# A change to a kernel

A Trainium2 kernel in raw Bass. Each change is traced through the code before it is run; then its result is given, and at the end why.

## The inputs

From the reference program:

~~~python
D_MODEL = 1024
BATCH = 1
SEQ = 512
DEPTH = 1
ATT_HEADS = 8
ATT_KV_HEADS = 2
ATT_HEAD_DIM = 128
ATT_GROUP = ATT_HEADS // ATT_KV_HEADS
ROPE_THETA = 500000.0
ROPE_FRACTION = 4
IDX_HEADS = 4
IDX_DIM = 64
TOPK_MAX = 256
Q_BLOCK = 128
SSM_EXPAND = 2
SSM_D_INNER = SSM_EXPAND * D_MODEL
SSM_HEAD_DIM = 64
SSM_HEADS = SSM_D_INNER // SSM_HEAD_DIM
SSM_GROUPS = 4
SSM_STATE = 128
SSM_CONV = 4
SSM_CHUNK = 128
N_BRANCHES = 2
EPS = 1e-6
ATT_Q_DIM = ATT_HEADS * ATT_HEAD_DIM
ATT_KV_DIM = ATT_KV_HEADS * ATT_HEAD_DIM
ATT_ROT_DIM = ATT_HEAD_DIM // ROPE_FRACTION
IDX_ROT_DIM = IDX_DIM // ROPE_FRACTION
SSM_CONV_DIM = SSM_D_INNER + 2 * SSM_GROUPS * SSM_STATE
IN_SPLITS = (ATT_Q_DIM, ATT_KV_DIM, ATT_KV_DIM, ATT_Q_DIM, IDX_HEADS * IDX_DIM, IDX_DIM, IDX_HEADS,
             SSM_D_INNER, SSM_CONV_DIM, SSM_HEADS, N_BRANCHES * D_MODEL)
IN_DIM = sum(IN_SPLITS)
CHUNK = 64
ATTN_HEAD_DIM = 64
ATTN_WIDTH = D_MODEL // 2
ATTN_HEADS = ATTN_WIDTH // ATTN_HEAD_DIM
def setup_inputs(seed=0):
    out = dict(first_inputs(seed))
    for name, value in second_inputs(seed + 1).items():
        if name != "x":
            out[name + "_2"] = value
    return out
def setup_inputs(seed=0):
    import zlib
    import numpy as np
    out = dict(_drawn_inputs(seed))
    spreads = {}
    factors = {'ada_b': 5.642,
     'q_norm_g': 8.0,
     'k_norm_g': 8.0,
     'idx_k_ln_g': 8.0,
     'idx_k_ln_b': 8.0,
     'conv_b': 8.0,
     'd_skip': 4.357,
     'ssm_norm_g': 2.681,
     'norm1_gain_2': 7.149,
     'attn_q_gain_2': 8.0,
     'attn_k_gain_2': 8.0,
     'attn_out_gain_2': 64.0,
     'dn_a_log_2': 3.39,
     'dn_out_gain_2': 22.613,
     'norm2_gain_2': 38.056,
     'peer_query_gain_2': 36.248,
     'attn_rel_bias_2': 4.335}
    for name, (base, spread) in spreads.items():
        noise = np.random.default_rng([zlib.crc32(name.encode()), seed]).standard_normal(out[name].shape)
        drawn = base * np.exp(spread * noise) if base else spread * noise
        out[name] = jnp.asarray(drawn.astype(out[name].dtype))
    for name, factor in factors.items():
        out[name] = (out[name] * factor).astype(out[name].dtype)
    return out
~~~

## The kernel

This version passes the check below. Parts that the changes do not touch are left out, as marked.

~~~python
import math
from contextlib import ExitStack
import concourse.bass as bass
from concourse import mybir
import numpy as np
F32 = mybir.dt.float32
I32 = mybir.dt.int32
U32 = mybir.dt.uint32
ALU = mybir.AluOpType
ACT = mybir.ActivationFunctionType
AX = mybir.AxisListType.X
P = 128
D = 1024
KD = D // P
T = 512
NT = T // P
H2, HT = T // 2, NT // 2
EPS = 1e-6
NEG = -1.0e30
SLOTS = 3
# ... lines 21 to 29 left out
BH, BD = 8, 64
DH, CH = 4, 64
# ... lines 32 to 45 left out
    at, out = 0, {}
# ... lines 47 to 51 left out
    def cut(name, c0, n, k0=0):
# ... lines 53 to 74 left out
class Signal:
    def __init__(self, ctx, nc, name):
        self.sem = ctx.enter_context(nc.semaphore(name))
        self.n = 0
def post(eng, ins, sig):
    ins.then_inc(sig.sem, 1)
    sig.n += 1
    eng.wait_ge(sig.sem, sig.n)
# ... lines 83 to 85 left out
        self.nc, self.ctx, self.dram, self.out = nc, ctx, dram, out
# ... lines 87 to 90 left out
        self.xT = sb("xT", [P, KD, T])
        self.hT = sb("hT", [P, KD, T])
        self.mod1 = sb("mod1", [P, 24])
        self.mod2 = sb("mod2", [P, 48])
        self.gate2 = sb("gate2", [P, D])
        self.ring = [sb(f"ring{i}", [P, KD, 512]) for i in range(SLOTS)]
        self.bank = [ctx.enter_context(nc.psum_tensor(f"bank{i}", [P, 512], F32)) for i in range(8)]
        self.vstep = Signal(ctx, nc, "vector_step")
        self.astep = Signal(ctx, nc, "scalar_step")
        self.gstep = Signal(ctx, nc, "gpsimd_step")
        self.loaded = [ctx.enter_context(nc.semaphore(f"weights_loaded{i}")) for i in range(SLOTS)]
        self.used = Signal(ctx, nc, "weights_used")
# ... lines 103 to 106 left out
        self.chunks = self.weight_chunks()
# ... lines 108 to 110 left out
    def const(self, name, n=None, p=P):
        at, w = CONST_AT[name]
        return self.consts[0:p, at:at + (n or w)]
    def col(self, name, i=0, n=1, p=P):
        at, _ = COL_AT[name]
        return self.cols[0:p, at + i:at + i + n]
    def row(self, name, p=P):
        at, w = ROW_AT[name]
# ... lines 119 to 121 left out
        at, out = 0, []
        for name, c, k0, n in WEIGHT_CHUNKS:
# ... lines 124 to 126 left out
    def stream(self, sp, last, ahead=SLOTS):
        upto = min(len(self.chunks), last + ahead)
        for g in range(self.issued, upto):
            if g >= SLOTS:
                sp.wait_ge(self.used.sem, g - SLOTS + 1)
            n = self.chunks[g][4]
            sp.dma_start(self.ring[g % SLOTS][:, :, 0:n], self.chunks[g][3]).then_inc(self.loaded[g % SLOTS], 16)
        self.issued = max(self.issued, upto)
    def take(self, pe, g):
        pe.wait_ge(self.loaded[g % SLOTS], 16 * (g // SLOTS + 1))
        return self.ring[g % SLOTS]
# ... lines 138 to 145 left out
        self.alone = len(self.gs[0])
        self.row_in = k.ctx.enter_context(k.nc.semaphore("mod_row_copied"))
        self.turned = k.ctx.enter_context(k.nc.semaphore("mod_row_turned"))
# ... lines 149 to 158 left out
        for kk in range(KD):
# ... lines 160 to 208 left out
        turned = ctx.enter_context(nc.semaphore("x_turned"))
        x_copied = ctx.enter_context(nc.semaphore("x_columns_copied"))
# ... lines 211 to 214 left out
        rooted = Signal(ctx, nc, "norm1_rooted")
# ... lines 216 to 288 left out
def norm_stage(k, name, gain, mod, shift, scale, tok, width):
    nc = k.nc
    act_squares, pool_scales = (1, 3, 5, 7), (2, 4, 7)
    with ExitStack() as ctx:
        sq = ctx.enter_context(nc.sbuf_tensor(f"{name}_squares", [P, KD, width], F32))
        rstd = ctx.enter_context(nc.sbuf_tensor(f"{name}_rstd", [P, width], F32))
        gs = ctx.enter_context(nc.sbuf_tensor(f"{name}_gain", [P, KD], F32))
# ... lines 296 to 298 left out
        rooted = Signal(ctx, nc, f"{name}_rooted")
        inverted = Signal(ctx, nc, f"{name}_rstd_ready")
# ... lines 301 to 346 left out
    def __init__(self, k, ctx, name, plan, banks=range(8), ring=None, width=T):
        self.k, self.banks, self.plan, self.width = k, list(banks), plan, width
        self.ring = k if ring is None else ring
        self.done = ctx.enter_context(k.nc.semaphore(f"{name}_product"))
        self.freed = Signal(ctx, k.nc, f"{name}_freed")
        self.made = self.taken = self.n_blocks = 0
# ... lines 353 to 380 left out
        ring = self.ring
# ... lines 382 to 408 left out
        sem, value = self.there[self.taken]
# ... lines 410 to 412 left out
def columns(gs, rhs):
    return [("columns", (g,), rhs, None) for g in gs]
def token_rows(gs, lhs):
    return [("rows", (g,), lhs, None) for g in gs]
def find(k, name, c0, n, k0=0):
# ... lines 418 to 472 left out
        rooted = Signal(ctx, nc, "head_roots")
        ready = Signal(ctx, nc, "rows_rotated")
        turned = ctx.enter_context(nc.semaphore("rows_turned"))
# ... lines 476 to 587 left out
        first = len(m.gs[0])
# ... lines 589 to 684 left out
def attention_stage(k, t):
    nc = k.nc
    scale = float(P) ** -0.5
    with ExitStack() as ctx:
# ... lines 689 to 701 left out
        copied = Signal(ctx, nc, "probsT_copied")
# ... lines 703 to 767 left out
        def _(act):
            def exps(h):
                for i in range(NT):
# ... lines 771 to 774 left out
                    post(act, act.activation(s[:, h % 2, s_at[i]:s_at[i] + w], s[:, h % 2, s_at[i]:s_at[i] + w], ACT.Exp,
                                             bias=top[:, h % 2, i:i + 1], accum_out=den[:, h % 2, i:i + 1]), exped)
# ... lines 777 to 811 left out
        t.merged = k.merged
# ... lines 813 to 825 left out
def ssm_projection_stage(k, t):
    nc = k.nc
    with ExitStack() as ctx:
# ... lines 829 to 859 left out
        def _(act):
# ... lines 861 to 867 left out
            for j in range(24):
                sem, value = pj.there[j + 1]
                act.wait_ge(sem, value)
                post(act, act.activation(t.xbcT[:, j, :], k.bank[(j + 1) % 8][:], ACT.Identity,
                                         bias=k.col("conv_b", j), scale=k.col("conv_w", 3 * 24 + j)), first_tap)
# ... lines 873 to 911 left out
def ssd_stage(k, t):
    nc = k.nc
    HG = SH // SG
    with ExitStack() as ctx:
# ... lines 916 to 932 left out
        ss = sb("group_squares", [P, 2])
# ... lines 934 to 939 left out
        turned = ctx.enter_context(nc.semaphore("unit_turned"))
# ... lines 941 to 953 left out
        rooted = Signal(ctx, nc, "unit_root")
        normed = Signal(ctx, nc, "unit_rstd_diagonal")
        back = ctx.enter_context(nc.semaphore("unit_turned_back"))
        stored = Signal(ctx, nc, "unit_stored")
# ... lines 958 to 963 left out
        def z_there(n):
            g, c = units[n]
            return (k.used.sem, z_chunks[g] + 1) if c == NT - 1 else (z_made, n + 1 - g)
# ... lines 967 to 981 left out
        def _(pe):
# ... lines 983 to 993 left out
            def front(n):
# ... lines 995 to 1001 left out
                pe.matmul(k.bank[1][:, P:2 * P], t.xbcT[:, 16 + g, cs], t.xbcT[:, 20 + g, cs],
                          start=True, stop=True).then_inc(turned, 1)
# ... lines 1004 to 1019 left out
            def turn_back(n):
                pe.wait_ge(normed.sem, n + 1)
                if n > 0:
                    pe.wait_ge(stored.sem, n)
# ... lines 1024 to 1046 left out
        def _(act):
# ... lines 1048 to 1054 left out
            def front(n):
                act.wait_ge(turned, n + 1)
# ... lines 1057 to 1102 left out
        def _(dve):
# ... lines 1104 to 1139 left out
            def norm(n):
                dve.wait_ge(rooted.sem, n + 1)
                if n > 1:
                    dve.wait_ge(back, n - 1)
                post(dve, dve.tensor_scalar(diag[:, n % 2, :], k.const("ident"), ss[:, n % 2:n % 2 + 1], None,
                                            ALU.mult), normed)
# ... lines 1146 to 1186 left out
def ssm_out_stage(k, t):
    nc = k.nc
    with ExitStack() as ctx:
        sig = ctx.enter_context(nc.sbuf_tensor("ssm_gate", [P, 8, H2], F32))
        term = ctx.enter_context(nc.sbuf_tensor("ssm_term", [P, H2], F32))
        first = slice(0, H2)
# ... lines 1193 to 1200 left out
        merged = Signal(ctx, nc, "branches_merged")
# ... lines 1202 to 1206 left out
        def _(sp):
            sp.dma_start(k.kept_y, t.xbcT[:, 0:16, H2:T]).then_inc(kept, 16)
            sp.dma_start(k.kept_merged, k.merged[:, :, H2:T]).then_inc(kept, 16)
# ... lines 1210 to 1212 left out
        def _(pe):
            def mod_columns(n):
# ... lines 1215 to 1219 left out
                last.then_inc(k.used.sem, 1)
# ... lines 1221 to 1224 left out
            pe.wait_ge(merged.sem, 8)
# ... lines 1226 to 1234 left out
        def _(dve):
            def mod_sums(n):
                g = m.later[n]
                w = k.take(dve, g)
                if n > 1:
                    dve.wait_ge(k.used.sem, m.later[n - 2] + 1)
# ... lines 1241 to 1248 left out
            dve.wait_ge(pj.freed.sem, 8)
# ... lines 1250 to 1262 left out
            dve.wait_ge(k.used.sem, m.later[-1] + 1)
            made = 4 * len(m.later)
# ... lines 1265 to 1277 left out
class Stage:
    def __init__(self, ticks, **programs):
        self.ticks, self.programs = ticks, programs
def alone(k, stage):
    def run(name, eng):
        if name in stage.programs:
            for _ in stage.programs[name](eng):
                pass
    with k.nc.Block() as block:
        @block.sync
        def _(sp):
            run("sync", sp)
        @block.tensor
        def _(pe):
            run("tensor", pe)
        @block.scalar
        def _(act):
            run("scalar", act)
# ... lines 1296 to 1301 stand in the diff
        yield base
        if n > 0:
            eng.wait_ge(left, engines * n)
        if name in stage.programs:
            for tick in stage.programs[name](eng):
                yield base + tick
        eng.sem_inc(left, 1)
        base += stage.ticks
class Woven:
    def __init__(self, program):
        self.program = program
        self.at = next(program, None)
    def upto(self, tick):
        while self.at is not None and self.at <= tick:
            self.at = next(self.program, None)
def beside(k, ctx, **lines):
    ends = {name: ctx.enter_context(k.nc.semaphore(f"{name}_left")) for name in lines}
    def run(name, eng):
        running = []
        for line, stages in lines.items():
            used = set(sum((list(stage.programs) for stage in stages), []))
            if name in used:
                running.append(Woven(chain(stages, name, eng, ends[line], len(used))))
        live = [w for w in running if w.at is not None]
        while live:
            first = min(live, key=lambda w: w.at)
            first.upto(first.at)
            live = [w for w in running if w.at is not None]
# ... lines 1330 to 1342 left out
class SmallRing:
    def __init__(self, k, ctx, name, wanted, slots, parts):
        self.slots, self.depth = slots, KD // parts
        self.chunks = []
        for g in wanted:
            label, c, k0, source, n = k.chunks[g]
            for low in range(0, KD, self.depth):
                self.chunks.append((label, c, k0, source[:, low:low + self.depth, :], n))
        self.loaded = [ctx.enter_context(k.nc.semaphore(f"{name}_loaded{i}")) for i in range(len(slots))]
        self.used = Signal(ctx, k.nc, f"{name}_used")
        self.issued = 0
    def stream(self, sp, last):
        for g in range(self.issued, min(len(self.chunks), last + 1)):
            n = len(self.slots)
            if g >= n:
                sp.wait_ge(self.used.sem, g - n + 1)
            sp.dma_start(self.slots[g % n][:, :, 0:self.chunks[g][4]], self.chunks[g][3]).then_inc(self.loaded[g % n], 16)
            self.issued = g + 1
    def take(self, pe, g):
        n = len(self.slots)
        pe.wait_ge(self.loaded[g % n], 16 * (g // n + 1))
        return self.slots[g % n]
class Half:
    def __init__(self, k, t, h):
        self.h = h
        self.tiles = (HT * h, HT * h + 1)
        self.tok = slice(H2 * h, H2 * (h + 1))
        self.bank = k.bank if h == 0 else k.bank[2:]
        a = t.arena
        def view(at, *dims, p=P):
            return cut(a, at, *dims, p=p)
        if h == 0:
            self.oa, self.zb, self.dT = view(14848, HT, 512), view(13824, HT, 512), view(10752, 12, H2)
            self.s, self.pT = view(15872, 2, 384), view(16640, 2, 384)
# ... lines 1377 to 1383 stand in the diff
            self.osq, self.junk = view(23040, HT, 512), view(24064, HT, 512)
            self.h_row = view(18944, HT, D)
            ring = [k.hT[:, b, self.tok] for b in range(4)] + [k.xT[:, b, self.tok] for b in range(4, 8)]
            self.queries = ring + ring
            self.qsq = view(23040, 4, H2)
            self.scores = [view(14848, 2048), view(16896, 2048)]
        else:
            self.oa, self.zb, self.dT = view(7168, HT, 512), view(8192, HT, 512), view(4096, 12, H2)
            self.s, self.pT = view(20992, 2, 896), view(22784, 2, 896)
            own = 20992
# ... lines 1394 to 1407 left out
        self.ob = view(own, HT, 512)
        self.at = view(own + 1024, HT, DH, P)
# ... lines 1410 to 1434 left out
def second_gates_stage(k, t, hf, ctx, ring, ba, banks, at, load=None):
# ... lines 1436 to 1442 left out
    stored = ctx.enter_context(nc.semaphore(f"rel_bias_stored_{tag}"))
# ... lines 1444 to 1449 left out
    def sync(sp):
        yield 0
        if hf.h == 1:
            sp.wait_ge(ring.used.sem, ba + 1)
            load(sp)
            return
        sp.dma_start(rb[:, 127:384], d["rel_bias_reversed"]).then_inc(bias_in, 16)
        yield 2
        sp.wait_ge(padded.sem, 1)
        rel = t.rel_scratch
        sp.dma_start(rel, rb[:]).then_inc(stored, 16)
        sp.wait_ge(stored, 16)
        near = bass.AP(tensor=rel.tensor, offset=0, ap=[[1, P], [384, BH], [1, 256]])
        sp.dma_start(t.near[:], near).then_inc(t.near_in, 16)
    def tensor(pe):
        yield 0
        w = ring.take(pe, ba)
        for kk in range(KD):
# ... lines 1468 to 1470 left out
        last.then_inc(ring.used.sem, 1)
        ring.used.n += 1
    def scalar(act):
        yield 1
        act.wait_ge(ring.used.sem, ba + 1)
# ... lines 1476 to 1512 left out
    return Stage(8, tensor=tensor, vector=vector, scalar=scalar, sync=sync)
def late_ssm_out_stage(k, t, hf, ctx, ring, load, span):
    nc = k.nc
    hT = k.hT[:, :, hf.tok]
    yT, merged = cut(t.arena, 3072, 16, H2), cut(t.arena, 7168, KD, H2)
    at, _ = ROW_AT["gate2_b"]
    sig = k.rows[:, at:at + 4 * H2].rearrange("p (j t) -> p j t", j=4)
    inputs_in = ctx.enter_context(nc.semaphore("second_half_inputs_in"))
    made = [ctx.enter_context(nc.semaphore(f"late_ssm_product{b}")) for b in range(2)]
# ... lines 1522 to 1529 left out
    def ready(n, b):
        before = sum(len(gs) for _, _, gs in groups[:n])
        last = 4 * (before + len(groups[n][2]) - 1) + 2 * b + 2
# ... lines 1533 to 1535 left out
    def sync(sp):
        yield 0
        sp.dma_start(yT, k.kept_y).then_inc(inputs_in, 16)
        sp.dma_start(merged, k.kept_merged).then_inc(inputs_in, 16)
        load(sp)
    def tensor(pe):
        step = 0
        for n, (kind, c, gs) in enumerate(groups):
            fixed = {"gate": hT, "branch": yT, "out": merged}[kind]
            for which, g in enumerate(gs):
                for i in range(4):
# ... lines 1547 to 1567 left out
                    if i == 3:
                        last.then_inc(ring.used.sem, 1)
                        ring.used.n += 1
                    elif i == 1 and which == len(gs) - 1:
                        last.then_inc(made[0], 1)
    def there(n, b):
        return (made[0], n + 1) if b == 0 else (ring.used.sem, groups[n][2][-1] + 1)
# ... lines 1575 to 1610 left out
def half_projection_stage(k, t, hf, ctx, ring, jobs, load, span):
# ... lines 1612 to 1622 left out
    rooted = Signal(ctx, nc, f"band_roots_{tag}")
# ... lines 1624 to 1626 left out
    turned = ctx.enter_context(nc.semaphore(f"band_rows_turned_{tag}"))
# ... lines 1628 to 1631 left out
    def sync(sp):
        yield 0
        load(sp)
    def tensor(pe):
        for n, _ in enumerate(pj.blocks(pe, grain=grain)):
            yield n * span // n_steps
        if hf.h == 1:
            for n in range(4):
                if n % 2 == 0:
                    yield span + 3 + 2 * n
                if n == 0:
                    pe.wait_ge(scaled.sem, 2)
                    pe.wait_ge(pj.freed.sem, len(pj.ends))
# ... lines 1645 to 1652 left out
                last.then_inc(turned, 1)
    def scalar(act):
# ... lines 1655 to 1686 left out
        if hf.h == 1:
            silu(0, 12)
            for n in range(4):
                yield span + 5 + n // 2 * 4
                act.wait_ge(turned, n + 1)
                dst = (t.qaT, t.kaT)[n // 2][:, 2 * (n % 2):2 * (n % 2) + 2, hf.tok]
                post(act, act.activation(dst, k.bank[6 + n % 2][:].rearrange("p (a t) -> p a t", a=2), ACT.Copy,
                                         scale=k.col(("attn_q_gain_2", "attn_k_gain_2")[n // 2])), turned_in)
    def vector(dve):
# ... lines 1696 to 1702 left out
        for w, x in enumerate((q_rows, k_rows)):
            yield after(HT * w + HT - 1) + 1
            dve.wait_ge(pj.freed.sem, HT * (w + 1))
# ... lines 1706 to 1710 left out
        at = after(3 * HT - 1) + 1
        yield at
        dve.wait_ge(rooted.sem, 1)
# ... lines 1714 to 1719 left out
        for j in range(12):
            yield max(after(3 * HT + j) + 1, at + 3)
            dve.wait_ge(pj.freed.sem, 3 * HT + j + 1)
# ... lines 1723 to 1728 left out
def band_setup_stage(k, t, hf, ctx):
    nc = k.nc
    turned = ctx.enter_context(nc.semaphore("band_turned"))
# ... lines 1732 to 1753 left out
    def scalar(act):
        yield 1
        for n in range(4):
            act.wait_ge(turned, n + 1)
            dst = (t.qaT, t.kaT)[n // 2][:, 2 * (n % 2):2 * (n % 2) + 2, hf.tok]
            post(act, act.activation(dst, k.bank[n][:].rearrange("p (a t) -> p a t", a=2), ACT.Copy,
                                     scale=k.col(("attn_q_gain_2", "attn_k_gain_2")[n // 2])), turned_in)
# ... lines 1761 to 1768 left out
    return Stage(3, tensor=tensor, vector=vector, scalar=scalar)
def band_stage(k, t, hf, ctx):
    nc, bank, tiles = k.nc, hf.bank, hf.tiles
    tag = "ab"[hf.h]
    scale = float(BD) ** -0.5
# ... lines 1774 to 1786 left out
    copied = Signal(ctx, nc, f"band_probsT_copied_{tag}")
# ... lines 1788 to 1791 left out
    def tensor(pe):
# ... lines 1793 to 1809 left out
        def values(h):
            if h > 0:
                pe.wait_ge(normed.sem, h)
            pe.wait_ge(copied.sem, len(pieces) * (h + 1))
# ... lines 1814 to 1857 left out
    def scalar(act):
        def exps(h, a):
# ... lines 1860 to 1863 left out
            post(act, act.activation(mine, mine, ACT.Exp, bias=top[:, h % 2, a:a + 1],
                                     accum_out=den[:, h % 2, a:a + 1]), exped)
# ... lines 1866 to 1881 left out
def delta_setup_stage(k, t, hf, ctx):
    nc, bank, dT = k.nc, hf.bank, hf.dT
# ... lines 1884 to 1888 left out
    rooted = Signal(ctx, nc, f"dn_roots_{tag}")
    inverted = Signal(ctx, nc, f"dn_inverse_roots_{tag}")
# ... lines 1891 to 1902 left out
    def tensor(pe):
# ... lines 1904 to 1926 left out
        pe.wait_ge(inverted.sem, 1)
# ... lines 1928 to 1970 left out
    def vector(dve):
# ... lines 1972 to 1988 left out
        dve.wait_ge(rooted.sem, 1)
# ... lines 1990 to 2012 left out
    return Stage(12, tensor=tensor, vector=vector, scalar=scalar)
def delta_solve_stage(k, t, hf, ctx):
# ... lines 2015 to 2020 left out
    class Lane:
        def __init__(self, a):
# ... lines 2023 to 2030 left out
            self.first, self.second = sem("dn_level_first"), sem("dn_level_second")
# ... lines 2032 to 2045 left out
    def tensor(pe):
        for c, lane, other, r in steps():
# ... lines 2048 to 2063 left out
            elif 0 <= m < n_lvl and part == 0:
# ... lines 2065 to 2069 left out
                last.then_inc(lane.first, 1)
            elif 0 <= m < n_lvl and part == 2:
# ... lines 2072 to 2076 left out
                last.then_inc(lane.second, 1)
            elif r == SOLVED:
                pe.wait_ge(lane.inverted.sem, 1)
# ... lines 2080 to 2091 left out
    def scalar(act):
        for c, lane, _, r in steps():
# ... lines 2094 to 2099 left out
            elif 0 <= m < n_lvl and part == 1:
                act.wait_ge(lane.first, m + 1)
# ... lines 2102 to 2107 left out
    def vector(dve):
        def v(ins):
            post(dve, ins, k.vstep)
        for c, lane, _, r in steps():
# ... lines 2112 to 2127 left out
                v(dve.tensor_tensor(lane.x, lane.x, bc(k.const("ident"), 1, full), ALU.add))
# ... lines 2129 to 2135 left out
                v(dve.tensor_tensor(lane.xT, lane.xT, bc(k.const("ident"), 1, full), ALU.add))
                post(dve, dve.tensor_tensor(lane.part, lane.lowT, bc(k.const(levels[0]), 1, full), ALU.mult), lane.begun)
            elif 0 <= m < n_lvl and part == 3:
                dve.wait_ge(lane.second, m + 1)
# ... lines 2140 to 2144 left out
                    mask = bc(k.const(levels[m + 1]), 1, full)
                    post(dve, dve.tensor_tensor(lane.part, lane.lowT, mask, ALU.mult), lane.begun)
    return Stage(SOLVED + 5, tensor=tensor, vector=vector, scalar=scalar)
def delta_scan_stage(k, t, hf, ctx):
    nc = k.nc
    tag = "ab"[hf.h]
    state, vnew = hf.state, hf.vnew
    kept = Signal(ctx, nc, f"dn_state_ready_{tag}")
    removed = ctx.enter_context(nc.semaphore(f"dn_state_weighted_{tag}"))
    state_read = ctx.enter_context(nc.semaphore(f"dn_query_products_{tag}"))
# ... lines 2155 to 2161 stand in the diff
    def rows(n):
        return n // 2, slice(CH * (n % 2), CH * (n % 2 + 1))
    def tensor(pe):
        for n in chunks:
            a, ps = rows(n)
            cs = slice(n * CH, (n + 1) * CH)
            yield 3 * n
            if n > 0 or hf.h == 0:
                pe.wait_ge(kept.sem, n + 1 - hf.h)
            for h in range(DH):
                last = pe.matmul(b3(0)[ps, h], hf.wT[:, a, h, ps], state[:, h], start=True, stop=True)
            last.then_inc(removed, 1)
            if n > 0:
                pe.wait_ge(stored.sem, n)
# ... lines 2176 to 2186 left out
    def vector(dve):
# ... lines 2188 to 2190 left out
        for n in chunks:
# ... lines 2192 to 2195 left out
            post(dve, dve.tensor_tensor(vnew[ps], u3, b3(0)[ps], ALU.subtract), v_ok)
            yield 3 * n + 1
            dve.wait_ge(state_read, n + 1)
            post(dve, dve.tensor_tensor(state, state, bc(t.egl[:, :, n], 2, [P, DH, P]), ALU.mult), k.vstep)
            yield 3 * n + 2
            dve.wait_ge(added, n + 1)
            post(dve, dve.tensor_tensor(state, state, b3(2), ALU.add), kept)
    def scalar(act):
        for n in chunks:
            a, ps = rows(n)
            yield 3 * n + 2
# ... lines 2207 to 2212 stand in the diff
    ss = t.mix_sums
    pj = Projection(k, ctx, f"second_out_{tag}", plan, banks=range(8) if hf.h == 0 else range(2, 8), ring=ring, width=H2)
    summed = Signal(ctx, nc, f"mix_squares_summed_{tag}")
    summed_v = Signal(ctx, nc, f"mix_squares_summed_by_vector_{tag}")
    rooted = Signal(ctx, nc, f"mix_roots_{tag}")
    inverted = Signal(ctx, nc, f"mix_rstd_ready_{tag}")
    band_ready = Signal(ctx, nc, f"band_rows_normed_{tag}")
    ready = Signal(ctx, nc, f"mix_rows_ready_{tag}")
    turned = ctx.enter_context(nc.semaphore(f"mix_turned_{tag}"))
    copied = Signal(ctx, nc, f"mix_columns_{tag}")
    ob4 = hf.ob.rearrange("p t (h d) -> p t h d", h=DH)
    zb4 = hf.zb.rearrange("p t (h d) -> p t h d", h=DH)
    def sync(sp):
        yield 0
        load(sp)
    def vector(dve):
# ... lines 2229 to 2234 left out
        dve.wait_ge(rooted.sem, 1)
# ... lines 2236 to 2247 left out
    def scalar(act):
        yield 0
        for a in range(HT):
            ins = act.activation(hf.junk[:, a, :], hf.oa[:, a, :], ACT.Square,
                                 scale=0.5, accum_out=ss[:, a:a + 1])
        post(act, ins, summed)
        yield 1
        act.wait_ge(summed_v.sem, 1)
        post(act, act.activation(ss[:], ss[:], ACT.Sqrt, bias=k.const("eps"), scale=1.0 / P), rooted)
        yield 2
        act.wait_ge(inverted.sem, 1)
# ... lines 2259 to 2261 left out
        for n, j in enumerate((0, 1, 2, 3, 4, 5, 6, 7)):
            yield 4 + n // 4
            gain = k.col("attn_out_gain_2", j) if j < 4 else k.col("dn_out_gain_2")
            if n % 2 == 0:
                act.wait_ge(turned, n // 2 + 1)
            post(act, act.activation(hf.mixT[:, j, :], bank[n // 2][:, (n % 2) * H2:(n % 2 + 1) * H2], ACT.Copy, scale=gain),
                 copied)
    def tensor(pe):
        for n, j in enumerate((0, 1, 2, 3, 4, 5, 6, 7)):
            yield 3 + n // 4
            src = hf.oa if j < 4 else hf.ob
            pe.wait_ge(band_ready.sem if j < 4 else ready.sem, 1)
# ... lines 2274 to 2276 left out
            if n % 2 == 1:
                last.then_inc(turned, 1)
        yield 6
        pe.wait_ge(copied.sem, 8)
        for n, _ in enumerate(pj.blocks(pe)):
            yield 6 + n * 16 // pj.n_blocks
    return Stage(25, tensor=tensor, vector=vector, scalar=scalar, sync=sync)
def norm3_stage(k, t, hf, ctx, name="norm3", gain="norm2_gain_2", shift=24, dst=None, nsq=None, bank=None):
    nc = k.nc
    bank = hf.bank if bank is None else bank
    dst, nsq = hf.mixT if dst is None else dst, hf.nsq if nsq is None else nsq
    tag = "ab"[hf.h]
    rstd, gs = t.norm_rstd, t.norm_gain
    squared = Signal(ctx, nc, f"{name}_squared_by_vector_{tag}")
    squared_a = Signal(ctx, nc, f"{name}_squared_by_scalar_{tag}")
    summed = ctx.enter_context(nc.semaphore(f"{name}_summed_{tag}"))
    rooted = Signal(ctx, nc, f"{name}_rooted_{tag}")
# ... lines 2294 to 2308 stand in the diff
            last = pe.transpose(bank[1 + n][:, j * P:(j + 1) * P], xh[:, 4 * side + j, a * P:(a + 1) * P], k.const("ident"))
        last.then_inc(x_turned, 1)
    def vector(dve):
        yield 0
        post(dve, dve.tensor_scalar(gs[:], k.mod2[:, shift + KD:shift + 2 * KD], 1.0, None, ALU.add), k.vstep)
        post(dve, dve.tensor_tensor(gs[:], gs[:], k.col(gain, 0, KD), ALU.mult), k.vstep)
        for g in (1, 3):
            yield g // 2
            two = slice(2 * g, 2 * g + 2)
            post(dve, dve.tensor_tensor(nsq[:, two, :], xh[:, two, :], xh[:, two, :], ALU.mult), squared)
        yield 4
        dve.wait_ge(rooted.sem, 1)
# ... lines 2321 to 2340 left out
    def scalar(act):
        for g in (0, 2):
            yield g // 2
            two = slice(2 * g, 2 * g + 2)
            post(act, act.activation(nsq[:, two, :], xh[:, two, :], ACT.Square), squared_a)
        yield 3
        act.wait_ge(summed, 1)
        post(act, act.activation(rstd[:], bank[0][:, 0:H2], ACT.Sqrt, bias=k.const("eps"), scale=1.0 / D), rooted)
        for n, (a, side) in enumerate(x_jobs):
            act.wait_ge(x_turned, n + 1)
            post(act, act.activation(hf.bounce[:, a, side * 512:(side + 1) * 512], bank[1 + n][:], ACT.Copy), x_copied)
        for j in range(KD):
            yield 6 + j // 2
            act.wait_ge(scaled.sem, j // 2 + 1)
# ... lines 2355 to 2361 stand in the diff
    turned = ctx.enter_context(nc.semaphore(f"rows_back_turned_{tag}"))
    copied = [Signal(ctx, nc, f"rows_back_{x}_{tag}") for x in ("even", "odd")]
    jobs = [(k.xT[:, :, hf.tok], hf.bounce, a, side) for a in range(HT) for side in range(2)]
    def tensor(pe):
        for n, (src, _, a, side) in enumerate(jobs):
            yield n // 2
            if n >= 6:
                pe.wait_ge(copied[n % 2].sem, (n - 6) // 2 + 1)
            for j in range(4):
                last = pe.transpose(bank[n % 6][:, j * P:(j + 1) * P], src[:, 4 * side + j, a * P:(a + 1) * P],
                                    k.const("ident"))
            last.then_inc(turned, 1)
    def scalar(act):
        for n, (_, dst, a, side) in list(enumerate(jobs))[0::2]:
            yield 1 + n // 2
            act.wait_ge(turned, n + 1)
            post(act, act.activation(dst[:, a, side * 512:(side + 1) * 512], bank[n % 6][:], ACT.Copy), copied[0])
    def vector(dve):
        for n, (_, dst, a, side) in list(enumerate(jobs))[1::2]:
            yield 1 + n // 2
            dve.wait_ge(turned, n + 1)
            post(dve, dve.tensor_copy(dst[:, a, side * 512:(side + 1) * 512], bank[n % 6][:]), copied[1])
    def sync(sp):
        yield 3
        sp.wait_ge(copied[0].sem, 2)
        sp.wait_ge(copied[1].sem, 2)
        sp.dma_start(t.x_scratch[:, HT * hf.h:HT * (hf.h + 1), :], hf.bounce).then_inc(t.x_stored, 16)
        sp.wait_ge(t.x_stored, 16 * (hf.h + 1))
    return Stage(6, tensor=tensor, vector=vector, scalar=scalar, sync=sync)
def repeated_rows_stage(k, t, hf, ctx, lead):
    nc, bank = k.nc, hf.bank
    repeated = ctx.enter_context(nc.semaphore("rows_repeated"))
    copied = Signal(ctx, nc, "repeated_rows_in")
    jobs = [(a, q, side) for a in range(HT) for q in range(4) for side in range(2)]
    def tensor(pe):
        for n, (a, q, side) in enumerate(jobs):
            yield lead + n
            if n >= 6:
                pe.wait_ge(copied.sem, n - 5)
# ... lines 2401 to 2408 left out
        pe.wait_ge(copied.sem, len(jobs))
# ... lines 2410 to 2417 left out
def early_query_stage(k, t, hf, ctx, plan, load):
    nc, bank = k.nc, k.bank
# ... lines 2420 to 2422 left out
    hf.rooted = Signal(ctx, nc, "early_query_roots")
    hf.scores_in = Signal(ctx, nc, "early_key_scores_in")
    hf.rows_in = Signal(ctx, nc, "early_rows_in")
# ... lines 2426 to 2428 left out
    rows_turned = ctx.enter_context(nc.semaphore("early_rows_turned"))
    pj = Projection(k, ctx, "early_queries", plan, banks=(2, 3, 4), width=H2)
    mine = t.q_rstd[:, 0:HT * RH].rearrange("p (a h) -> p a h", a=HT)
    sums3 = bank[6][:, 0:HT * RH].rearrange("p (a h) -> p a h", a=HT)
    chunks = 4
    parts = [(range(0, 2), 0), (range(2, 4), 0), (range(4), 1)]
    parts += [(range(4 * n, 4 * n + 4), a) for n in range(1, chunks) for a in range(HT)]
    at = [0, 1, 3, 5, 7, 9]
    jobs = [(a, side) for a in range(HT) for side in range(2)]
    def sync(sp):
        yield 0
        load(sp)
    def tensor(pe):
        def score(m):
            blocks, a = parts[m]
            pe.wait_ge(pj.freed.sem, blocks[-1] + 1)
# ... lines 2445 to 2473 left out
        pe.wait_ge(t.keys_in, 32)
# ... lines 2475 to 2489 left out
    def scalar(act):
# ... lines 2491 to 2498 left out
        def score(m):
            blocks, a = parts[m]
            act.wait_ge(scored, m + 1)
            if m == 0:
                act.wait_ge(t.x_stored, 16)
# ... lines 2504 to 2519 left out
        for w in range(2):
            post(act, act.activation(keyT[:, w, :], bank[5][:, w * P:(w + 1) * P], ACT.Copy,
                                     scale=k.col("peer_query_gain_2", w)), keys_ok)
# ... lines 2523 to 2534 left out
    return Stage(20, tensor=tensor, scalar=scalar, sync=sync)
def query_stage(k, t, hf, ctx, ring, plan, load):
    nc, d, bank = k.nc, k.dram, hf.bank
# ... lines 2538 to 2541 left out
    rooted = Signal(ctx, nc, f"query_roots_{tag}")
# ... lines 2543 to 2545 left out
    mine = t.q_rstd[:, HT * RH * hf.h:HT * RH * (hf.h + 1)]
    def sync(sp):
        yield 0
        load(sp)
    def tensor(pe):
# ... lines 2551 to 2558 left out
        for n, _ in enumerate(pj.blocks(pe)):
            yield n * 32 // pj.n_blocks
            ready = pj.finished(n) - 3
# ... lines 2562 to 2567 left out
        pe.wait_ge(pj.freed.sem, 16)
# ... lines 2569 to 2598 left out
    def vector(dve):
        yield 36
        dve.wait_ge(rooted.sem, 1)
        yield 44
        dve.wait_ge(scores_in.sem, 4 * HT)
    return Stage(45, tensor=tensor, vector=vector, scalar=scalar, sync=sync)
def beat(u, s):
    return (RK * u + s) * 5 // 4
def expert_stage(k, t, halves, late, query_chunks, late_in, late_ring):
# ... lines 2608 to 2612 left out
    with ExitStack() as ctx:
# ... lines 2614 to 2681 left out
        last_in, taken, turn, before, seat, landing = {}, {}, [], [], [], []
# ... lines 2683 to 2702 left out
        def _(pool):
            for n, (kind, u, s) in enumerate(order):
# ... lines 2705 to 2711 left out
                if not before[n]:
                    if seat[n] >= GR:
                        pool.wait_ge(late_ring.used.sem, len(late_ring.chunks))
                    elif seat[n] >= 12:
                        pool.wait_ge(late_in.used.sem, len(late_in.chunks))
                    elif seat[n] >= GR - 4 * SLOTS:
                        pool.wait_ge(k.used.sem, query_chunks[seat[n] // 4] + 1)
# ... lines 2719 to 2731 left out
        def arrived(eng, job):
            n = place[job]
            eng.wait_ge(here[landing[n]], 16 * turn[n])
            return space(n)
        @block.vector
        def _(dve):
# ... lines 2738 to 2751 left out
            def route(u):
# ... lines 2753 to 2781 left out
                if i < HT:
                    dve.wait_ge(halves[0].rooted.sem, h // 2 + 1)
# ... lines 2784 to 2862 left out
        def _(act):
# ... lines 2864 to 2899 left out
            def coefs(u, n, at):
# ... lines 2901 to 2905 left out
                for s in range(8):
# ... lines 2907 to 2909 left out
                    act.activation(diag[job % DR], k.const("ident32"), ACT.Copy,
                                   scale=coef_stacked[u % 2][:, 8 * n + s:8 * n + s + 1]).then_inc(diag_ok.sem, 1)
# ... lines 2912 to 2975 left out
def second_block(k):
    nc = k.nc
    with ExitStack() as ctx:
# ... lines 2979 to 2982 left out
        t.x_scratch = nc.dram_tensor("x_rows_scratch", (P, NT, D), F32, kind="Internal").ap()
# ... lines 2984 to 3000 left out
        t.mix_sums = sb("mix_sums", [P, HT + HT * DH])
# ... lines 3002 to 3004 left out
        t.keys, t.keys_in = cut(t.arena, 18944, 2, P), ctx.enter_context(nc.semaphore("sub_keys_loaded"))
        t.x_stored = ctx.enter_context(nc.semaphore("x_rows_stored"))
        first, second = Half(k, t, 0), Half(k, t, 1)
        t.qaT, t.kaT = k.hT[:, 0:4, :], k.hT[:, 4:8, :]
        t.halves = (first, second)
        t.tail = sb("dn_raw_tail", [P, 12, 3])
        t.betaT, t.gcT = cut(t.arena, 9216, T, p=DH), cut(t.arena, 9728, T, p=DH)
        ba = find(k, "w_in_2", BA0, 8)[0]
        chunks = sum((find(k, "w_in_2", c, n) for c, n in ((QA0, 512), (KA0, 512), (VA0, 512), (QKV0, 1536), (ZB0, 512))), [])
        out_chunks, query_chunks = find(k, "w_out_2", 0, 1024), find(k, "peer_w_query_2", 0, 2048)
        n_out = out_chunks[0]
        with ExitStack() as now:
            t.near, t.near_in = first.near, now.enter_context(nc.semaphore("near_bias_in"))
            again = []
            for c in range(2):
# ... lines 3020 to 3026 stand in the diff
                ring.stream(sp, 1)
# ... lines 3028 to 3044 stand in the diff
        n_out = 2 * len(out_chunks)
        def pairs(lo, hi):
            return [("columns", (g, g + 1), second.mixT, None) for g in range(lo, hi, 2)]
        spare = k.ring[query_chunks[-1] % SLOTS]
        late_in = SmallRing(k, ctx, "late_projection_weights", chunks, [spare[:, 0:4, :], spare[:, 4:8, :]], 2)
        def load_queries(sp):
            k.stream(sp, query_chunks[-1])
            sp.wait_ge(k.used.sem, query_chunks[-1] + 1)
            late_in.stream(sp, 1)
        late = [early_query_stage(k, t, first, ctx, columns(query_chunks, first.mixT), load_queries),
                half_projection_stage(k, t, second, ctx, late_in, [(g, g + 1) for g in range(0, len(late_in.chunks), 2)],
# ... lines 3056 to 3065 left out
def recycle(nc):
    ids = sorted(set(nc.released_uncleared_semaphores))
    runs = []
    for n in ids:
        if runs and runs[-1][1] == n:
            runs[-1][1] = n + 1
        else:
            runs.append([n, n + 1])
    for first, end in runs:
        nc.gpsimd.sem_clear(range(first, end))
    nc.all_engine_barrier()
# ... lines 3077 to 3080 left out
        with nc.sbuf_tensor("merged", [P, KD, T], F32) as k.merged:
# ... lines 3082 to 3141 left out
def kernel(**inputs):
# ... lines 3143 to 3146 left out
    dram = {n: nc.dram_tensor(f"in_{n}", a.shape, mybir.dt.from_np(a.dtype), kind="ExternalInput").ap()
# ... lines 3148 to 3152 left out
~~~

## The check

Each version is built for the chip and then run in the instruction-level simulator with its race detector on. The run must end, and the outputs must be finite and agree with the reference within bounds. A version can fail by a data race, a semaphore race, a deadlock, NaN or inf, wrong values, a read of memory that it has not written, or a refusal by the build. The simulator fills memory that was never written with NaN and refuses most reads of bytes that still belong to an earlier tile.

## Change 1, to the kernel above

~~~diff
--- before.py
+++ after.py
@@ -1296,6 +1296,19 @@
         @block.vector
         def _(dve):
             run("vector", dve)
+def together(*stages):
+    def merged(name):
+        def program(eng):
+            running = [Woven(stage.programs[name](eng)) for stage in stages if name in stage.programs]
+            live = [w for w in running if w.at is not None]
+            while live:
+                first = min(live, key=lambda w: w.at)
+                yield first.at
+                first.upto(first.at)
+                live = [w for w in running if w.at is not None]
+        return program
+    names = set(sum((list(stage.programs) for stage in stages), []))
+    return Stage(max(stage.ticks for stage in stages), **{name: merged(name) for name in names})
 def chain(stages, name, eng, left, engines=4):
     base = 0
     for n, stage in enumerate(stages):
@@ -1377,7 +1390,7 @@
             own = 15872
             self.kdec, squares = view(19968, HT, 512), 20992
             spare = [22016 + 512 * i for i in range(6)] + [squares, squares + 512, 12800, 13312]
-            self.vnew = view(22016, DH, P)
+            self.vnew = view(12800, DH, P)
             self.rr, self.eg = view(22528, H2, p=2 * DH), view(22784, H2, p=DH)
             self.mixT = view(20992, KD, H2)
             self.nsq, self.bounce = view(23040, KD, H2), view(14848, HT, D)
@@ -2155,7 +2168,7 @@
     v_ok = Signal(ctx, nc, f"dn_v_new_ready_{tag}")
     added = ctx.enter_context(nc.semaphore(f"dn_chunk_products_{tag}"))
     mixed = ctx.enter_context(nc.semaphore(f"dn_outputs_mixed_{tag}"))
-    stored = Signal(ctx, nc, f"dn_chunk_stored_{tag}")
+    hf.chunk_stored = stored = Signal(ctx, nc, f"dn_chunk_stored_{tag}")
     chunks = range(H2 // CH)
     def b3(i):
         return hf.bank[i][:].rearrange("p (h l) -> p h l", h=DH)
@@ -2207,6 +2220,133 @@
             act.wait_ge(mixed, n + 1)
             post(act, act.activation(hf.ob[ps, a, :], hf.bank[1][ps, :], ACT.Copy), stored)
     return Stage(13, tensor=tensor, vector=vector, scalar=scalar)
+def first_out_stages(k, t, hf, ctx, out_chunks):
+    nc, bank = k.nc, hf.bank
+    ss = t.mix_sums
+    summed_v = Signal(ctx, nc, "first_mix_squares_summed")
+    rooted = Signal(ctx, nc, "first_mix_roots")
+    inverted = Signal(ctx, nc, "first_band_rstd_ready")
+    band_ready = Signal(ctx, nc, "first_band_rows_normed")
+    ready = Signal(ctx, nc, "first_mix_rows_ready")
+    turned = ctx.enter_context(nc.semaphore("first_mix_turned"))
+    copied = Signal(ctx, nc, "first_mix_columns")
+    made = ctx.enter_context(nc.semaphore("first_out_product"))
+    freed = Signal(ctx, nc, "first_out_taken")
+    ob4 = hf.ob.rearrange("p t (h d) -> p t h d", h=DH)
+    zb4 = hf.zb.rearrange("p t (h d) -> p t h d", h=DH)
+    eps, ident = k.const("eps"), k.const("ident")
+    sums_at = [slice(HT + a * DH, HT + (a + 1) * DH) for a in range(HT)]
+    acc = [5, 3, 0, 2]
+    def product(pe, n, k0):
+        w = k.take(pe, out_chunks[n // 4])
+        for kk in range(k0, k0 + 4):
+            last = pe.matmul(bank[acc[n // 2]][:, (n % 2) * H2:(n % 2 + 1) * H2], w[:, kk, (n % 4) * P:(n % 4 + 1) * P],
+                             hf.mixT[:, kk, :], start=(n % 2 == 0 and kk == 0), stop=(n % 2 == 1 and kk == KD - 1))
+        return last
+    def square_rows(dve, a):
+        post(dve, dve.tensor_tensor(hf.osq[:, a], hf.ob[:, a], hf.ob[:, a], ALU.mult), k.vstep)
+        post(dve, dve.tensor_reduce(ss[:, sums_at[a]], hf.osq[:, a].rearrange("p (h d) -> p h d", h=DH), AX, ALU.add), summed_v)
+    def scale_rows(dve, a):
+        dve.wait_ge(rooted.sem, a + 2)
+        post(dve, dve.reciprocal(ss[:, sums_at[a]], ss[:, sums_at[a]]), k.vstep)
+        for h in range(DH):
+            at = HT + a * DH + h
+            ins = dve.scalar_tensor_tensor(ob4[:, a, h], ob4[:, a, h], ss[:, at:at + 1], zb4[:, a, h], ALU.mult, ALU.mult)
+        post(dve, ins, ready)
+    def root_rows(act, a):
+        act.wait_ge(summed_v.sem, a + 1)
+        post(act, act.activation(ss[:, sums_at[a]], ss[:, sums_at[a]], ACT.Sqrt, bias=eps, scale=1.0 / P), rooted)
+    def turn_rows(pe, a, b):
+        pe.wait_ge(ready.sem, a + 1)
+        for h in range(DH):
+            last = pe.transpose(bank[b][:, h * P:(h + 1) * P], ob4[:, a, h], ident)
+        last.then_inc(turned, 1)
+    def copy_rows(act, a, b):
+        act.wait_ge(turned, a + 3)
+        post(act, act.activation(hf.mixT[:, 4:8, a * P:(a + 1) * P], bank[b][:].rearrange("p (h t) -> p h t", h=DH), ACT.Copy,
+                                 scale=k.col("dn_out_gain_2")), copied)
+    def early_vector(dve):
+        yield 1
+        dve.wait_ge(rooted.sem, 1)
+        post(dve, dve.reciprocal(ss[:, 0:HT], ss[:, 0:HT]), inverted)
+        yield 8
+        dve.wait_ge(hf.chunk_stored.sem, 2)
+        square_rows(dve, 0)
+        yield 10
+        scale_rows(dve, 0)
+    def early_scalar(act):
+        yield 0
+        for a in range(HT):
+            post(act, act.activation(hf.junk[:, a, :], hf.oa[:, a, :], ACT.Square, scale=0.5, accum_out=ss[:, a:a + 1]), k.astep)
+        post(act, act.activation(ss[:, 0:HT], ss[:, 0:HT], ACT.Sqrt, bias=eps, scale=1.0 / P), rooted)
+        yield 1
+        act.wait_ge(inverted.sem, 1)
+        for a in range(HT):
+            ins = act.activation(hf.oa[:, a, :], hf.oa[:, a, :], ACT.Copy, scale=ss[:, a:a + 1])
+        post(act, ins, band_ready)
+        for j in range(4):
+            yield 4
+            if j % 2 == 0:
+                act.wait_ge(turned, j // 2 + 1)
+            post(act, act.activation(hf.mixT[:, j, :], bank[3 + j // 2][:, (j % 2) * H2:(j % 2 + 1) * H2], ACT.Copy,
+                                     scale=k.col("attn_out_gain_2", j)), copied)
+        yield 9
+        root_rows(act, 0)
+        yield 12
+        copy_rows(act, 0, 4)
+    def early_tensor(pe):
+        yield 3
+        pe.wait_ge(band_ready.sem, 1)
+        for j in range(4):
+            for a in range(HT):
+                c = (j % 2) * H2 + a * P
+                last = pe.transpose(bank[3 + j // 2][:, c:c + P], hf.oa[:, a, j * P:(j + 1) * P], ident)
+            if j % 2 == 1:
+                last.then_inc(turned, 1)
+        for n, tick in enumerate((6, 7, 9, 10)):
+            yield tick
+            if n == 0:
+                pe.wait_ge(copied.sem, 4)
+            product(pe, n, 0)
+        yield 11
+        turn_rows(pe, 0, 4)
+    def late_vector(dve):
+        yield 0
+        square_rows(dve, 1)
+        yield 2
+        scale_rows(dve, 1)
+        for n in range(KD):
+            yield 6 + n // 2 * 2
+            if n % 4 >= 2:
+                dve.wait_ge(k.used.sem, out_chunks[n // 4] + 1)
+            else:
+                dve.wait_ge(made, n // 4 + 1)
+            mine = k.xT[:, n, hf.tok]
+            out = bank[acc[n // 2]][:, (n % 2) * H2:(n % 2 + 1) * H2]
+            post(dve, dve.scalar_tensor_tensor(mine, out, k.mod2[:, 16 + n:17 + n], mine, ALU.mult, ALU.add), freed)
+    def late_scalar(act):
+        yield 1
+        root_rows(act, 1)
+        yield 4
+        copy_rows(act, 1, 1)
+    def late_tensor(pe):
+        yield 0
+        for n in range(4, KD):
+            product(pe, n, 0)
+        yield 3
+        turn_rows(pe, 1, 1)
+        yield 5
+        pe.wait_ge(copied.sem, 6)
+        for n in range(KD):
+            yield 5 + n
+            last = product(pe, n, 4)
+            if n % 4 == 3:
+                last.then_inc(k.used.sem, 1)
+                k.used.n += 1
+            elif n % 4 == 1:
+                last.then_inc(made, 1)
+    return (Stage(13, tensor=early_tensor, vector=early_vector, scalar=early_scalar),
+            Stage(15, tensor=late_tensor, vector=late_vector, scalar=late_scalar))
 def second_out_stage(k, t, hf, ctx, ring, plan, load):
     nc, bank = k.nc, hf.bank
     tag = "ab"[hf.h]
@@ -2294,15 +2434,8 @@
     scaled = Signal(ctx, nc, f"{name}_scaled_{tag}")
     xh = k.xT[:, :, hf.tok]
     x_turned = ctx.enter_context(nc.semaphore(f"{name}_x_turned_{tag}"))
-    x_copied = Signal(ctx, nc, f"{name}_x_rows_{tag}")
+    hf.x_copied = x_copied = Signal(ctx, nc, f"{name}_x_rows_{tag}")
     x_jobs = [(a, side) for a in range(HT) for side in range(2)] if hf.h == 0 else []
-    def sync(sp):
-        yield 0
-        if x_jobs:
-            sp.dma_start(t.keys[:, 0, :], k.dram["peer_sub_keys_1_2"]).then_inc(t.keys_in, 16)
-            sp.dma_start(t.keys[:, 1, :], k.dram["peer_sub_keys_2_2"]).then_inc(t.keys_in, 16)
-            sp.wait_ge(x_copied.sem, len(x_jobs))
-            sp.dma_start(t.x_scratch[:, HT * hf.h:HT * (hf.h + 1), :], hf.bounce).then_inc(t.x_stored, 16)
     def turn_x(pe, n):
         a, side = x_jobs[n]
         for j in range(4):
@@ -2355,7 +2488,17 @@
             last = act.activation(dst[:, j, :], dst[:, j, :], ACT.Identity, bias=k.mod2[:, shift + j:shift + j + 1],
                                   scale=gs[:, j:j + 1])
         post(act, last, k.astep)
-    return Stage(11, tensor=tensor, vector=vector, scalar=scalar, sync=sync)
+    return Stage(11, tensor=tensor, vector=vector, scalar=scalar)
+def first_rows_store_stage(k, t, hf, out_chunks, at):
+    def sync(sp):
+        yield at
+        k.stream(sp, out_chunks[-1])
+        sp.wait_ge(k.used.sem, out_chunks[-1] + 1)
+        sp.dma_start(t.keys[:, 0, :], k.dram["peer_sub_keys_1_2"]).then_inc(t.keys_in, 16)
+        sp.dma_start(t.keys[:, 1, :], k.dram["peer_sub_keys_2_2"]).then_inc(t.keys_in, 16)
+        sp.wait_ge(hf.x_copied.sem, 2 * HT)
+        sp.dma_start(t.x_scratch[:, HT * hf.h:HT * (hf.h + 1), :], hf.bounce).then_inc(t.x_stored, 16)
+    return Stage(at + 1, sync=sync)
 def rows_stage(k, t, hf, ctx):
     nc, bank = k.nc, hf.bank
     tag = "ab"[hf.h]
@@ -3020,7 +3163,7 @@
                 again += [find(k, "w_in", GS0 + 512 * c, 512)[0]]
                 again += [find(k, "w_branch_ssm", 512 * c, 512, k0)[0] for k0 in (0, D)]
             again += find(k, "w_out", 0, 1024) + [ba]
-            ring = SmallRing(k, now, "second_half_weights", again, [k.ring[n_out % SLOTS][:], k.ring[(n_out + 1) % SLOTS][:]], 1)
+            ring = SmallRing(k, now, "second_half_weights", again, [k.ring[(n_out + n) % SLOTS][:] for n in range(SLOTS)], 1)
             def load_first(sp):
                 k.stream(sp, chunks[-1], 1)
                 sp.wait_ge(k.used.sem, chunks[-1])
@@ -3028,17 +3171,21 @@
             beside(k, now, gates=[second_gates_stage(k, t, first, now, k, ba, k.bank[0:2], 19968)],
                    first_projection=[half_projection_stage(k, t, first, now, k, [(g,) for g in chunks], load_first, 112)])
             hT = k.hT[:, :, second.tok]
+            def load_second(sp):
+                sp.wait_ge(k.used.sem, chunks[-1] + 1)
+                ring.stream(sp, len(again) - 1)
+                for n in range(2):
+                    sp.wait_ge(ring.used.sem, len(again) - 2 + n)
+                    k.stream(sp, n_out + n, 1)
+            first_out, rest_of_out = first_out_stages(k, t, first, now, out_chunks)
             beside(k, now, delta=[band_setup_stage(k, t, first, now), band_stage(k, t, first, now), delta_setup_stage(k, t, first, now),
-                                  delta_solve_stage(k, t, first, now), delta_scan_stage(k, t, first, now)],
-                   late_output=[late_ssm_out_stage(k, t, second, now, ring, lambda sp: ring.stream(sp, len(again) - 1), 70),
+                                  delta_solve_stage(k, t, first, now), together(delta_scan_stage(k, t, first, now), first_out),
+                                  rest_of_out, norm3_stage(k, t, first, now)],
+                   late_output=[late_ssm_out_stage(k, t, second, now, ring, load_second, 70),
                                 norm3_stage(k, t, second, now, "norm2b", "norm1_gain_2", 0, hT, cut(t.arena, 3072, KD, H2), k.bank[6:8]),
                                 second_gates_stage(k, t, second, now, ring, len(again) - 1, k.bank[6:8], 5120,
-                                                   lambda sp: k.stream(sp, n_out, 2))])
-        recycle(nc)
-        with ExitStack() as now:
-            alone(k, second_out_stage(k, t, first, now, k, columns(out_chunks, first.mixT),
-                                      lambda sp: k.stream(sp, out_chunks[-1])))
-            alone(k, norm3_stage(k, t, first, now))
+                                                   lambda sp: k.stream(sp, n_out + 2, 1))],
+                   stores=[first_rows_store_stage(k, t, first, out_chunks, 95)])
         recycle(nc)
         slots = [cut(t.arena, at, KD // 2, 512) for at in (4096, 0, 2048)]
         ring = SmallRing(k, ctx, "late_weights", out_chunks + query_chunks, slots, 2)
~~~

### Trace

1. Hunks in order.
- `together` is new: it merges the programs of several stages per engine by tick.
- `self.vnew` for half 0 moves from words 22016 to 12800..13311 of the arena.
- `stored` of the scan is also named `hf.chunk_stored`.
- `first_out_stages` is new: banks 0 to 5, mixT, osq, junk, oa, ob, ss, nine semaphores.
- `norm3_stage` loses `sync`; `hf.x_copied` is exposed.
- `first_rows_store_stage` is new: the key loads and x store, at tick 95.
- The small ring gets three slots; `load_second` is new; the gates load becomes `k.stream(sp, n_out + 2, 1)`.
- The delta line gains the output stages and norm3; the `alone` calls and one `recycle` go.

2. Ring slots. `again` has 2*3 + 2 + 1 = 9 chunks, slots g % 3. `load_first` waits `chunks[-1]` uses and then does `ring.stream(sp, 1)`: slots n_out%3 and (n_out+1)%3, whose last chunks n_out-3 and n_out-2 are used. Is the third slot, holding n_out-1, free? `load_second` first waits `chunks[-1] + 1`, so yes. Chunks 6, 7, 8 are last in slots 0, 1, 2.

3. Handing slots back. n=0 waits `ring.used` >= 7 (chunk 6 used) and streams n_out into slot 0; n=1 waits 8 and streams n_out+1 into slot 1. The gates' sync waits `ba + 1` = 9 and streams n_out+2 into slot 2. With `ahead=1`, `upto` = last + 1, one chunk each. The eight uses that `load_second` needs come from gate, branch and out chunks inside the late stage itself, so that stage can end. `take` waits `16 * (g // SLOTS + 1)` per slot semaphore, with one load in flight on each. Closed.

4. Does the store stage stream too early? `k.stream(sp, out_chunks[-1])` reaches n_out+3. If it preceded the gates' sync in program order it would load n_out+2 without the ring wait. The gates' base is the late stage's ticks + 11; the span is 70, and its `Stage(...)` line is left out. It stays below 95 if those ticks are under 84. Then only n_out+3 is issued, after `used` >= n_out+1, into the slot of n_out. Not shown to fail.

5. Can the PE deadlock? `product(pe, 0, 0)` needs n_out loaded, which needs the PE's own last use of ring chunk 6, near tick 61 of 70. The scan's base is the sum of four stages whose totals are left out; the product sits six ticks later. Nothing printed puts it before tick 61. Chunk n_out+1 is taken only 13 or more ticks after the scan base, against about 70. Open but plausible.

6. vnew. Words 12800..13311 lie in `dT` (10752 + 12*256 = 13824), from block 8 on: the value columns. `spare` already lists 12800 and 13312 as space for later temporaries, so those columns are dead before the scan. Are spares read in the scan? The printed scan lines read `hf.wT`, `u3`, `state`, `t.egl` and write `vnew`; ten spares fit five arrays for each of two lanes. The old vnew overlaid spare 22016 in the same way. The allocation lines are left out; no conflict shows.

7. Buffers written beside the scan. mixT is 20992..23039, osq 23040..24063, junk 24064..25087. All lie over squares, rr, eg and spares; rr and eg overlap spare 22528, so they are dead by the solve. kdec ends at 20991; ob and `at` occupy 15872..17919. The chain's `left` wait puts every engine past the solve first. Old vnew at 22016 would have met mixT block 4, which explains its move.

8. Banks in the early stage. The printed scan uses banks 0, 1, 2. Band transposes go to 3 and 4, copied by ScalarE after `turned` 1 and 2. Product n=0 waits `copied` >= 4 before writing bank 5, then n=2 writes bank 3; `turn_rows` reuses 4. The late line's printed banks are 6 and 7 for norm2b and the gates; the late SSM stage's are left out. No collision shows.

9. Accumulation. n=0, kk=0 has start: it clears the whole bank's bits. n=1, kk=0 has none and its columns' bits are clear, so it overwrites, as the Trainium skill's PSUM page states. The k0=4 products add later. Bank 3 restarts with n=2; banks 0 and 2 with n=4 and 6, after the scan has left. Nothing else writes 5 or 3 in between. Closed.

10. Counts. `rooted`: band 1, rows 2 and 3; `scale_rows` waits a+2. `summed_v` 1, 2. `turned`: 2 for the band, 3 and 4 for rows; `copy_rows` waits a+3. `copied`: 4, 5, 6; the late PE waits 6. `made` 1 after n=1, 2 after n=5; `k.used` after n=3 and n=7. VectorE reads n=0,1 after `made` 1, n=2,3 after out chunk 0, n=4,5 after `made` 2, n=6,7 after chunk 1. Each bank is finished when read, while the PE is in another one.

11. Woven order. VectorE tick 8 waits `chunk_stored` 2, posted by ScalarE at tick 5 (3n+2, n=1). ScalarE tick 9 waits VectorE tick 8; VectorE tick 10 waits ScalarE tick 9; PE tick 11 waits VectorE tick 10; ScalarE tick 12 waits PE tick 11. ob tile 0 holds chunks 0 and 1, tile 1 the rest, so `square_rows(dve, 0)` and later scan stores touch different bytes. No cycle.

12. Shared norm buffers. `rstd, gs = t.norm_rstd, t.norm_gain` now serve norm2b and norm3 in the same block. Can VectorE overwrite gs while ScalarE still scales norm2b by it? On each engine the gates' chain wait on `left`, at late ticks + 11, covers norm2b on all engines. norm3 starts at scan base + 13 + 15. If the gates' base comes first in program order, that wait orders both buffers. Both bases depend on left-out ticks; the constant 95 fits this ordering.

13. Removed sync. The delta line's engine set is computed from the programs by `len(used)`, so losing norm3's sync is counted correctly; the late line keeps sync from its first stage. Key loads go to 18944, formerly scan data, but wait `k.used` for the last out chunk. That product follows the chain wait for all engines' scan. The x store waits `x_copied` >= 4, the four jobs. `x_copied` exists because `norm3_stage` is called before `beside` emits. The later waits for `keys_in` 32 and `x_stored` 16 stay as before.

14. bounce is 14848..16895 over oa and ob, written by norm3 after the chain wait for the output stage. Operands are legal: PSUM is read by ScalarE or VectorE with one PSUM input. About 20 more semaphores are live at once; the total cannot be formed from the printed lines.

15. Weighing. No printed line yields a fault. The riskiest new access is the write of `gs`/`rstd` by the first half's norm3 beside norm2b, closed by the gates stage's `eng.wait_ge(left, engines * n)` if it is emitted earlier, which unseen tick totals leave slightly open. Next come the position of tick 95 and the PE order of the early products. The forecast is a pass, with a race as the main alternative.

Verdict before the run: it passes the check (chance of passing: 75 in 100).

### Result

The version passed the check. It also gave the right result on a Trainium2 chip.

## Why change 1 passed

A near version failed with a data race:

~~~text
PsumBankConflict: PSUM bank conflict (core 0): DVE READ(bank5) and the earlier PE WRITE(bank5) both use PSUM bank 5, partitions 0-31, and nothing orders them: the earlier instruction is PE instruction #2535 and engine DVE is only synchronized with PE instructions through #2534.
Prior Instruction I-7120 :  PE Matmult wait:S[weights_loaded1]>=304 out=[dt.float32@bank5_set+256:[[512, 128], [1, 256]]] in=[dt.float32@second_arena_set+22016:[[25104, 128], [1, 256]], dt.float32@ring1_set+2176:[[4096, 128], [1, 128]]] start_tensor_calc=False stop_tensor_calc=False tile_size=(128, 128) tile_position=(0, 0) 
[cut]
~~~

From that version to this one:

~~~diff
--- before.py
+++ after.py
@@ -2317,9 +2317,9 @@
         scale_rows(dve, 1)
         for n in range(KD):
-            yield 6 + n
-            if n % 4 == 3:
+            yield 6 + n // 2 * 2
+            if n % 4 >= 2:
                 dve.wait_ge(k.used.sem, out_chunks[n // 4] + 1)
             else:
-                dve.wait_ge(made, n - n // 4 + 1)
+                dve.wait_ge(made, n // 4 + 1)
             mine = k.xT[:, n, hf.tok]
             out = bank[acc[n // 2]][:, (n % 2) * H2:(n % 2 + 1) * H2]
@@ -2344,5 +2344,5 @@
                 last.then_inc(k.used.sem, 1)
                 k.used.n += 1
-            else:
+            elif n % 4 == 1:
                 last.then_inc(made, 1)
     return (Stage(13, tensor=early_tensor, vector=early_vector, scalar=early_scalar),
~~~

The easiest break is in `first_out_stages`. For even n, blocks n and n+1 share bank `acc[n // 2]`, in columns 0 to 255 and 256 to 511, and VectorE drains finished blocks while TensorE works on later ones.

In this version `made` rises only at `n % 4 == 1` and `k.used` only at `n % 4 == 3`. Both blocks of a pair wait for the pair's last matmul, through `dve.wait_ge(made, n // 4 + 1)` or `dve.wait_ge(k.used.sem, out_chunks[n // 4] + 1)`. By then TensorE writes another bank or has finished the product.

The near version waited `made >= n - n // 4 + 1`, which is 1 for n=0, met by block 0's own last matmul. Block 1's matmuls into bank 5 could then run beside VectorE's read of block 0. The message fits: the write is at `bank5_set+256`, with weights `ring1_set+2176` = 4*512 + 128, and mixT at 22016 = 20992 + 4*256. That is n=1, kk=4. VectorE was synchronized only through #2534, one instruction short of #2535.

The deciding rule is on the Trainium skill's PSUM page and in the message: two engines must be ordered per bank and quadrant, even at disjoint columns. The page says such an overlap raises `PSUM_COLLISION` on the chip; the near version was not run there. This version gave the right result on the chip.

The trace in hindsight. The forecast was right. Step 10 decided it: it lists `made` 1 after n=1 and 2 after n=5, `k.used` after n=3 and n=7, and closes with each bank finished when read. One statement is false: step 5 says that the totals of the four stages before the scan are left out, but `Stage(3, ...)` of `band_setup_stage` and `Stage(12, ...)` of `delta_setup_stage` are printed, and so is `Stage(SOLVED + 5, ...)` of the solve; only the band stage's total and the value of `SOLVED` are missing. The scan's base still cannot be formed, so the step's open conclusion stands. Step 15 nevertheless ranked `gs`/`rstd` as the riskiest access, not the shared bank.

Steps 4, 5 and 12 rested on tick totals in left-out lines. Step 6's "five arrays for each of two lanes" was a guess. Step 13's "formerly scan data" has no printed support. Step 14's "About 20 more semaphores" is close to what is printed: nine in `first_out_stages`, seven in the first half's `norm3_stage`, one for the ring's third slot and one for the `stores` line. The pass settles the doubts on stream order, early product deadlock, norm buffers and semaphore space for this build.

To carry over. To check, when two output blocks share one PSUM bank and quadrant under one start and one stop, as here, and another engine drains them during the product: that the wait for the first block covers the last matmul of the second, since disjoint columns do not separate the engines.
